# A change to a kernel

A Trainium2 kernel in raw Bass. Each change is traced through the code before it is run; then its result is given, and at the end why.

## The inputs

From the reference program:

~~~python
D_MODEL = 1024
BATCH = 1
SEQ = 512
DEPTH = 1
HEAD_DIM = 64
SWA_Q_HEADS = 8
SWA_KV_HEADS = 2
SWA_GROUP = SWA_Q_HEADS // SWA_KV_HEADS
WINDOW = 128
DIFF_HEADS = 4
DIFF_V_DIM = 2 * HEAD_DIM
SWA_WIDTH = SWA_Q_HEADS * HEAD_DIM
DIFF_WIDTH = DIFF_HEADS * DIFF_V_DIM
MIX_WIDTH = SWA_WIDTH + DIFF_WIDTH
QA_COLS = SWA_Q_HEADS * HEAD_DIM
KA_COLS = SWA_KV_HEADS * HEAD_DIM
VA_COLS = SWA_KV_HEADS * HEAD_DIM
QB_COLS = DIFF_HEADS * 2 * HEAD_DIM
KB_COLS = DIFF_HEADS * 2 * HEAD_DIM
VB_COLS = DIFF_HEADS * DIFF_V_DIM
IN_COLS = QA_COLS + KA_COLS + VA_COLS + QB_COLS + KB_COLS + VB_COLS
IN_SPLITS = (QA_COLS, QA_COLS + KA_COLS, QA_COLS + KA_COLS + VA_COLS,
             QA_COLS + KA_COLS + VA_COLS + QB_COLS,
             QA_COLS + KA_COLS + VA_COLS + QB_COLS + KB_COLS)
Q_BLOCK = 128
D_FF = 4 * D_MODEL
CONV_WIDTH = 3
EPS = 1e-6
N_HEADS = 16
ATTN_WIDTH = N_HEADS * HEAD_DIM
KV_LATENT = 128
IDX_HEADS = 8
IDX_DIM = 64
TOPK_MAX = 256
RNN_WIDTH = 1024
def setup_inputs(seed=0):
    out = dict(first_inputs(seed))
    for name, value in second_inputs(seed + 1).items():
        if name != "x":
            out[name + "_2"] = value
    return out
def setup_inputs(seed=0):
    import zlib
    import numpy as np
    out = dict(_drawn_inputs(seed))
    spreads = {}
    factors = {'diff_lq1': 8.0,
     'conv_b': 2.714,
     'norm_gain_2': 6.655,
     'b_merge_2': 37.799,
     'kv_norm_gain_2': 8.0,
     'idx_ln_gain_2': 8.0,
     'idx_ln_bias_2': 8.0,
     'conv_b_2': 24.26,
     'b_rg_a_2': 64.0,
     'b_rg_x_2': 64.0,
     'final_norm_gain_2': 31.111}
    for name, (base, spread) in spreads.items():
        noise = np.random.default_rng([zlib.crc32(name.encode()), seed]).standard_normal(out[name].shape)
        drawn = base * np.exp(spread * noise) if base else spread * noise
        out[name] = __import__('jax').numpy.asarray(drawn.astype(out[name].dtype))
    for name, factor in factors.items():
        out[name] = (out[name] * factor).astype(out[name].dtype)
    return out
~~~

## The kernel

This version passes the check below. Parts that the changes do not touch are left out, as marked.

~~~python
from contextlib import ExitStack
import concourse.bass as bass
from concourse import mybir
F32 = mybir.dt.float32
F32R = mybir.dt.float32r
I32 = mybir.dt.int32
ALU = mybir.AluOpType
ACT = mybir.ActivationFunctionType
AX_X = mybir.AxisListType.X
P = 128
S = 512
D = 1024
DC = D // P
NB = S // P
# ... lines 15 to 54 left out
def build(nc, panels, xT, cols_in, lamv_in, wi_in, rgw_in, uk_in, uv_in, outT):
    spill = nc.dram_tensor("x2_spill", (P, DC, S), F32, kind="Internal").ap()
    with ExitStack() as ctx:
# ... lines 58 to 68 left out
        XH = at("XH", [P, DC, S], 16, F32R)
        XL = at("XL", [P, DC, S], 32, F32R)
# ... lines 71 to 115 left out
        MD = at("MD", [P, 1152], 166)
# ... lines 117 to 141 left out
        PG = ctx.enter_context(nc.psum_tensor("PG", [P, 4, S], F32))
        PX = ctx.enter_context(nc.psum_tensor("PX", [P, 4, S], F32))
        BANKS = {"n2": [PX[:, 1, :], PX[:, 0, :], PX[:, 2, :], PG[:, 1, :], PX[:, 3, :], PG[:, 0, :]],
                 "n4": [PX[:, 0, :], PX[:, 1, :], PX[:, 2, :], PX[:, 3, :], PG[:, 0, :], PG[:, 1, :]]}
        for banks in BANKS.values():
            banks += banks[:2]
        TURN = {"n2": 0, "n4": 1}
# ... lines 149 to 178 left out
        SSB = small(NB)
        MSV = small(NB)
        MSR = small(NB)
        RTK = small(3 * NB)
# ... lines 183 to 197 left out
        dve_step = sem("dve_step")
        named = {}
        def once(name):
            if name not in named:
                named[name] = sem(name)
            return named[name]
# ... lines 204 to 223 left out
            sp.dma_start(RAW[:, 1, :], panels[1]).then_inc(raw_in[1], 16)
            sp.dma_start(LV[:], lamv_in).then_inc(loaded_lam, 16)
            with sp.Fori(1, NPANELS // 2) as i:
                for s in range(2):
                    sp.wait_ge(w_lo, i * 2 + (s - 1))
                    sp.dma_start(RAW[:, s, :], panels[bass.ds(i * 2 + s, 1), :, :].rearrange("a p n -> p (a n)"))\
                        .then_inc(raw_in[s], 16)
            for k in range(4):
                sp.wait_ge(once("out_ready"), 2 * k + 2)
                sp.dma_start(outT.rearrange("(c p) n -> p c n", p=P)[:, 2 * k:2 * k + 2, :], SQ2[:, 2 * k:2 * k + 2, :])\
                    .then_inc(stored, 16)
            sp.wait_ge(stored, 64)
        @block.gpsimd
        def _(pool):
            pool.memset(O1024[:], 1.0 / 1024).then_inc(consts, 1)
            pool.memset(IDN[:], 0.0).then_inc(consts, 1)
            pool.wait_ge(consts, 2)
            pool.affine_select(out=IDN[:], in_=IDN[:], compare_op=ALU.not_equal, fill=1.0, base=0,
                               pattern=[[-1, P]], channel_multiplier=1).then_inc(consts, 1)
            dist_i = PD[0][:, 0, :]
            pool.iota(EC[:].bitcast(I32), pattern=[[-1, S]], base=(NB - 1) * P, channel_multiplier=1).then_inc(consts, 1)
            pool.wait_ge(consts, 4)
            pool.tensor_copy(dist_i, EC[:].bitcast(I32)).then_inc(consts, 1)
            pool.wait_ge(consts, 5)
            pool.affine_select(out=EC[:], in_=dist_i, compare_op=ALU.is_ge, fill=FAR,
                               base=(NB - 1) * P, pattern=[[-1, S]], channel_multiplier=1).then_inc(consts, 1)
            pool.wait_ge(consts, 6)
            pool.affine_select(out=PD[1][:, 0, 0:256], in_=EC[:, 2 * P:], compare_op=ALU.is_ge, fill=FAR,
                               base=-1, pattern=[[1, 256]], channel_multiplier=-1).then_inc(consts, 1)
            pool.memset(O512[:], 1.0 / 512).then_inc(consts, 1)
            pool.memset(O128[:], 1.0 / 128).then_inc(consts, 1)
            for p in range(2, NPANELS):
                if LO_ON_DVE[p]:
                    continue
                s = p % 2
                pool.wait_ge(w_hi, p + 1)
                if LO_ON_DVE[p - 1]:
                    pool.wait_ge(w_lo, p)
                for q in range(4):
                    piece = slice(512 * q, 512 * q + 512)
                    ins = pool.tensor_tensor(WL[:, s].rearrange("p a b -> p (a b)")[:, piece], RAW[:, s, piece],
                                             WH[:, s].rearrange("p a b -> p (a b)")[:, piece].bitcast(F32), ALU.subtract)
# ... lines 266 to 272 stand in the diff
                order = [(m, c) for m in range(2) for c in range(DC)]
                if ready is not None:
                    order = [(m, c) for c in range(DC) for m in range(2)]
                for m, c in order:
                    if ready is not None and m == 0:
                        pe.wait_ge(ready[0], ready[1] + c + 1)
                    ms = slice(m * P, (m + 1) * P)
                    o = PG[:, 2 * s + m, :]
                    pe.matmul(o, WH[:, s, c, ms], xh[:, c, :], start=(c == 0), stop=False)
                    pe.matmul(o, WH[:, s, c, ms], xl[:, c, :], start=False, stop=False)
# ... lines 283 to 288 stand in the diff
                if piece == 0:
                    pe.wait_ge(w_lo, p + 1)
                    pe.wait_ge(evac, p - 1)
                passes = [(m, c, w, x) for m in range(2) for c in range(DC) for w, x in ((WH, XH), (WH, XL), (WL, XH))]
                for n in range(6 * piece, 6 * piece + 6):
                    m, c, w, x = passes[n]
                    mm = pe.matmul(PG[:, 2 * s + m, :], w[:, s, c, m * P:(m + 1) * P], x[:, c, :],
# ... lines 296 to 306 stand in the diff
            def mean_square(name, parts, bank=1, warm=0):
                for k, (signal, value, tile) in enumerate(parts):
                    if warm and k == 2:
                        keep_warm(8)
                    pe.wait_ge(signal, value)
                    mm = pe.matmul(PX[:, bank, :], O1024[:], tile, start=(k == 0), stop=(k == len(parts) - 1))
                mm.then_inc(once(name + "_sum"), 1)
            def keep_warm(n):
                for _ in range(n):
                    pe.matmul(PX[:, 3, 0:P], O1024[:], O1024[:], start=True, stop=True)
            def gemm_sums(name, norm, src, xh=XH, xl=XL, ready=None):
                gemm(name, xh, xl, ready)
                acc, sq = once(norm + "_acc"), once(norm + "_sq")
                mean_square(norm, [(acc, 1, src[:, 0, :]), (acc, 1, src[:, 1, :]), (sq, 4, src[:, 6, :]), (sq, 4, src[:, 7, :])],
                            warm=1)
                if name != "out2":
# ... lines 323 to 331 stand in the diff
                pe.wait_ge(w_lo, p + 1)
                if half == 0:
                    pe.wait_ge(evac, p - 2)
                for t in range(NB):
                    o = PG[:, (t + 2) % NB, :] if f else PX[:, t, :]
                    ts = slice(t * P, (t + 1) * P)
                    for c in range(4):
                        wh, wl = (w[:, p % 2].rearrange("p a b -> p (a b)")[:, c * S:(c + 1) * S] for w in (WH, WL))
                        ah, al = (a[:, q % 2, 4 * half + c, ts] for a in (AH, AL))
                        pe.matmul(o, ah, wh, start=(half == 0 and c == 0), stop=False)
                        pe.matmul(o, al, wh, start=False, stop=False)
                        mm = pe.matmul(o, ah, wl, start=False, stop=(half == 1 and c == 3))
                    if half == 1 and t < NB - 1:
                        mm.then_inc(once("dn_tile"), 1)
                mm.then_inc(panel_done, 1)
            def turn_back(norm, y, c, tiles):
                for t in tiles:
                    o = BANKS[norm][c][:, t * P:(t + 1) * P]
                    src = y[:, t, c * P:(c + 1) * P]
                    mm = pe.matmul(o, src, DG[:, t, :], start=True, stop=True)
                if NB - 1 in tiles:
                    mm.then_inc(once("tok_turned"), 1)
            def turn_all(norm, y, last_out):
                pe.wait_ge(once("tok_factor"), 4 * TURN[norm] + 2)
                for c in range(4):
                    turn_back(norm, y, c, (0, 1))
                pe.wait_ge(once("tok_factor"), 4 * TURN[norm] + 3)
                for c in range(4):
                    turn_back(norm, y, c, (2,))
                turn_back(norm, y, 4, (0, 1, 2))
                last_out()
                turn_back(norm, y, 5, (0, 1, 2))
                pe.wait_ge(once("tok_factor"), 4 * TURN[norm] + 4)
                for c in range(6):
                    turn_back(norm, y, c, (3,))
            def turn_rest(norm, y, new):
                def chunk_done(c):
                    pe.wait_ge(once(new), c + 1)
                    turn_back(norm, y, 6 + c, range(NB))
                return chunk_done
            pe.wait_ge(consts, 3)
            pe.wait_ge(raw_in[0], 16)
# ... lines 374 to 380 left out
            def fill_piece(n):
                k, piece = divmod(n, 8)
                m, quarter = divmod(piece, 4)
# ... lines 384 to 391 left out
                for c in (2 * quarter, 2 * quarter + 1):
                    for w, x in ((WH, XH), (WH, XL), (WL, XH)):
                        mm = pe.matmul(PX[:, 2, :], w[:, s, c, m * P:(m + 1) * P], x[:, c, :],
                                       start=(c == 0 and w is WH and x is XH), stop=(c == DC - 1 and w is WL))
# ... lines 396 to 401 left out
            def out_pass(o, p, t, c, c0, xh_first=False):
                s = p % 2
                wh, wl = (w[:, s].rearrange("p a b -> p (a b)")[:, (c - c0) * S:(c - c0 + 1) * S] for w in (WH, WL))
                xh, xl = (x[:, c, t * P:(t + 1) * P] for x in (XH, XL))
                pe.matmul(o, xh, wh, start=(c == c0), stop=False)
                pe.matmul(o, xl, wh, start=False, stop=False)
                return pe.matmul(o, xh, wl, start=False, stop=(c == c0 + 3))
# ... lines 409 to 548 left out
            turn_all("n2", Y4, lambda: pe.wait_ge(evac, FIRST["out1"][0] + 4))
            def unit_turn(pre, src, u, qb, maps):
# ... lines 551 to 553 left out
                for m in range(maps):
                    for kb in range(qb + 1):
                        mm = pe.transpose(PX[:, m, kb * P:(kb + 1) * P], src[u % 3][:, m, kb * P:(kb + 1) * P], IDN[:])
                mm.then_inc(once(pre + "_turned"), 1)
            gemm_norm("up0", "n3", SQY, "x2_split", chunk_done=turn_rest("n2", Y4, "x2_new"))
            gemm("up1")
            for q, nxt in enumerate(["up2", "up3", None, None]):
# ... lines 561 to 563 left out
                if nxt:
                    gemm(nxt)
            turn_all("n4", F4, lambda: pe.wait_ge(evac, FIRST["dn3"][0] + 4))
            def w_idx():
                pe.wait_ge(once("wi_split"), 2)
                for c in range(DC):
                    o = PX[0:8, 0, :]
                    pe.matmul(o, WIH[:, c, :], XH[:, c, :], start=(c == 0), stop=False)
                    pe.matmul(o, WIL[:, c, :], XH[:, c, :], start=False, stop=False)
                    mm = pe.matmul(o, WIH[:, c, :], XL[:, c, :], start=False, stop=(c == DC - 1))
# ... lines 574 to 588 left out
            gemm_norm("in2a", "n5", SQF, "x3_split", {1: w_idx, 2: kv_sums, 3: ln_sums, 4: turns},
                      turn_rest("n4", F4, "x3_new"))
# ... lines 591 to 603 left out
            gemm("xr")
            p0 = FIRST["rg"][0]
            pe.wait_ge(loaded_b2, 48)
            for t in range(4):
# ... lines 608 to 614 left out
                one_panel(p0 + 2 * t, p0 % 2)
                one_panel(p0 + 2 * t + 1, (p0 + 1) % 2)
            gemm("wr", RH, RL, ready=(once("rg_lo"), 0))
            def filler(u):
                k, piece = divmod(u, 8)
                m, quarter = divmod(piece, 4)
# ... lines 621 to 629 left out
                for c in (2 * quarter, 2 * quarter + 1):
                    for w, x in ((WH, XH), (WH, XL), (WL, XH)):
                        mm = pe.matmul(PX[:, 2, :], w[:, s, c, m * P:(m + 1) * P], x[:, c, :],
                                       start=(c == 0 and w is WH and x is XH), stop=(c == DC - 1 and w is WL))
# ... lines 634 to 672 left out
            one_panel(FIRST["ga"][0], FIRST["ga"][0] % 2)
# ... lines 674 to 698 left out
            for k in range(1, 4):
                one_panel(FIRST["mga"][0] + k, (FIRST["mga"][0] + k) % 2)
            gemm("ap", RH, OLO, ready=(once("o_split"), 0))
            gemm_sums("out2", "n6", GA, ready=(once("m_split"), 0))
        @block.scalar
        def _(act):
            step_ = Count(act_step)
# ... lines 706 to 721 left out
            def hi_squares(name, norm, dst, src):
                p0 = FIRST[name][0]
                for k in range(4):
# ... lines 725 to 728 left out
                    act.activation(dst[:, 2 * k:2 * k + 2, :], src[:, 2 * k:2 * k + 2, :], ACT.Square)\
                        .then_inc(once(norm + "_sq"), 1)
            def factor(name, dst, bank=1, count=1):
# ... lines 732 to 734 left out
                step_(act.activation(dst, PX[:, bank, :], ACT.Ln, bias=EPST))
                act.wait_ge(act_step, step_.n)
                act.activation(dst, dst, ACT.Exp, scale=-0.5).then_inc(once(name + "_r"), 1)
            def half_squares(norm, y, t, f, dump):
                act.activation(dump[:, 4 * f + t, :], y[:, t, f * S:(f + 1) * S], ACT.Square,
                               accum_out=(SSB if f else SSA)[:, t:t + 1]).then_inc(once("tok_sum"), 1)
            def token_factors(norm, y, last_out, dump, ahead):
                for t in range(NB):
                    if t < 3:
                        act.wait_ge(once("tok_y"), 3 * TURN[norm] + t + 1)
                    else:
                        act.wait_ge(*last_out)
                    half_squares(norm, y, t, 1, dump)
                    if t == 0:
                        act.wait_ge(once("tok_half"), TURN[norm] + 1)
                    act.wait_ge(once("tok_sum"), 8 * TURN[norm] + 5 + t)
                    act.activation(MSR[:, t:t + 1], SSB[:, t:t + 1], ACT.Sqrt, bias=MSV[:, t:t + 1], scale=1.0 / 1024)\
                        .then_inc(once("tok_root"), 1)
                hi_ahead(ahead)
            def squares(name, dst, src):
                for k in range(4):
                    act.activation(dst[:, 2 * k:2 * k + 2, :], src[:, 2 * k:2 * k + 2, :], ACT.Square)\
                        .then_inc(once(name + "_sq"), 1)
            def split(name, ready, src, cname=None, dst=XH, tiles=range(DC)):
                for c in tiles:
                    if ready is not None:
                        act.wait_ge(once(ready), c + 1)
                    if cname is None:
                        act.activation(dst[:, c, :], src[:, c, :], ACT.Copy).then_inc(once(name), 1)
                    else:
                        act.activation(dst[:, c, :], src[:, c, :], ACT.Copy, scale=col(cname, c)).then_inc(once(name), 1)
# ... lines 766 to 769 left out
            for k in range(4):
                act.wait_ge(loaded_x[k], 16)
                for c in (2 * k, 2 * k + 1):
                    act.activation(XH[:, c, :], XT[:, c, :], ACT.Copy, scale=col("attn_pre", c)).then_inc(once("x1_hi"), 1)
# ... lines 774 to 819 left out
            def mix_hi(k, tiles=None):
                for c in tiles or [3 + k]:
                    act.wait_ge(once("mix_y"), c + 1)
                    act.activation(XH[:, c, :], MIX[:, c, :], ACT.Copy).then_inc(once("mix_hi"), 1)
# ... lines 824 to 853 left out
            for t in range(NB):
                if t % 2 == 0:
                    act.wait_ge(*((once("y1_out"), 1) if t == 0 else (evac, FIRST["out1"][0] + 3)))
                half_squares("n2", Y4, t, 0, SQY)
            token_factors("n2", Y4, (evac, FIRST["out1"][0] + 4), SQY, FIRST["out1"][0] + 3)
# ... lines 859 to 904 left out
            for t in range(NB):
                if t % 2 == 0:
                    act.wait_ge(*((once("f_out"), 1) if t == 0 else (evac, p0 + 2)))
                half_squares("n4", F4, t, 0, SQF)
            hi_ahead(p0 + 2)
            token_factors("n4", F4, (evac, p0 + 4), SQF, p0 + 3)
# ... lines 911 to 962 left out
            for t in range(4):
# ... lines 964 to 970 left out
                for m in range(2):
                    step_(act.activation(r_[:, m, :], PX[:, m, :], ACT.Tanh, bias=HALF_B[:, 2 * t + m:2 * t + m + 1], scale=0.5))
# ... lines 973 to 978 left out
                act.wait_ge(act_step, step_.n)
# ... lines 980 to 1065 left out
        def _(dve):
            step_ = Count(dve_step)
            def link(ins):
                step_(ins)
                dve.wait_ge(dve_step, step_.n)
            def add_pairs(name, sq, last):
                for k in range(1, last + 1):
                    dve.wait_ge(once(name + "_sq"), k + 1)
                    ins = dve.tensor_tensor(sq[:, 0:2, :], sq[:, 0:2, :], sq[:, 2 * k:2 * k + 2, :], ALU.add)
                    if k < last:
                        link(ins)
                ins.then_inc(once(name + "_acc"), 1)
            def split(name, hi_name, src, cname=None, dh=XH, dl=XL, tiles=range(DC)):
                for c in tiles:
                    dve.wait_ge(once(hi_name), c + 1)
                    if cname is None:
                        ins = dve.tensor_tensor(dl[:, c, :], src[:, c, :], dh[:, c, :].bitcast(F32), ALU.subtract)
                    else:
                        ins = dve.scalar_tensor_tensor(out=dl[:, c, :], in0=src[:, c, :], scalar=col(cname, c),
# ... lines 1085 to 1093 left out
            def lo_ahead(p):
                if p + 2 < NPANELS and LO_ON_DVE[p + 2]:
                    if not LO_ON_DVE[p + 1]:
                        dve.wait_ge(w_lo, p + 2)
                    lo(p % 2, p + 3)
            def evac_sums(name, norm, sq, out):
                p0 = FIRST[name][0]
                for k in range(4):
                    dve.wait_ge(panel_done, p0 + k + 1)
                    out(k, psum_of(p0 + k), k % 2).then_inc(evac, 1)
                    lo_ahead(p0 + k)
                    if k == 2:
                        add_pairs(norm, sq, 2)
# ... lines 1107 to 1133 left out
            step_(dve.tensor_scalar(SUBLN, col("subln", 0), 1.0 - LAMBDA_INIT, None, ALU.mult))
            dve.wait_ge(loaded_lam, 16)
            for k in range(2):
                dve.tensor_tensor_reduce(out=R[:, k * HD:(k + 1) * HD], in0=LV[:, 2 * k, :], in1=LV[:, 2 * k + 1, :], scale=1.0,
                                         scalar=0.0, op0=ALU.mult, op1=ALU.add, accum_out=LDOT[:, k:k + 1])\
                    .then_inc(once("lam_dot"), 1)
            lru = col("lru", 0, 8)
            link(dve.tensor_scalar(SP[:, 0:8], lru, -1.0, None, ALU.mult))
            dve.tensor_tensor(SP[:, 0:8], SP[:, 0:8], lru, ALU.max).then_inc(once("lru_abs"), 1)
            step_(dve.tensor_scalar(NSK, col("sinks", 0, 8), -1.0, None, ALU.mult))
# ... lines 1144 to 1147 left out
            link(dve.tensor_scalar(LDOT[:, 0:1], LDOT[:, 0:1], LAMBDA_INIT, None, ALU.add))
            link(dve.tensor_tensor(LAM, LDOT[:, 0:1], LDOT[:, 1:2], ALU.subtract))
            dve.wait_ge(once("lru_exp"), 1)
            link(dve.tensor_scalar(SP[:, 0:8], SP[:, 8:16], 2.0, None, ALU.add))
            link(dve.reciprocal(SP[:, 0:8], SP[:, 0:8]))
            link(dve.tensor_tensor(SP[:, 0:8], SP[:, 0:8], SP[:, 8:16], ALU.mult))
            link(dve.tensor_tensor(SP[:, 8:16], SP[:, 0:8], SP[:, 0:8], ALU.mult))
            link(dve.tensor_scalar(SP[:, 16:24], SP[:, 8:16], 1.0 / 17, 1.0 / 15, ALU.mult, ALU.add))
            for d in (13, 11, 9, 7, 5, 3, 1):
                link(dve.tensor_tensor(SP[:, 16:24], SP[:, 16:24], SP[:, 8:16], ALU.mult))
                link(dve.tensor_scalar(SP[:, 16:24], SP[:, 16:24], 1.0 / d, None, ALU.add))
            link(dve.tensor_tensor(SP[:, 16:24], SP[:, 16:24], SP[:, 0:8], ALU.mult))
            link(dve.tensor_scalar(SP[:, 8:16], lru, -1.0, 0.0, ALU.mult, ALU.max))
            link(dve.scalar_tensor_tensor(out=SP[:, 0:8], in0=SP[:, 16:24], scalar=2.0, in1=SP[:, 8:16],
                                          op0=ALU.mult, op1=ALU.add))
            step_(dve.tensor_scalar(NEG_SP4, SP[:, 0:8], -4.0, None, ALU.mult))
            step_(dve.tensor_scalar(HALF_B, COL[:, COLS["b_rg_a"]:COLS["b_rg_a"] + 16], 0.5, None, ALU.mult))
            step_(dve.tensor_scalar(HALF_M, COL[:, COLS["b_merge"]:COLS["b_merge"] + 16], 0.5, None, ALU.mult))
            link(dve.tensor_scalar(POS_SP4, SP[:, 0:8], 4.0, None, ALU.mult))
            dve.wait_ge(once("n1_r"), 1)
            dve.wait_ge(once("q_scales"), 8)
            for k in range(3):
                dve.wait_ge(panel_done, k + 1)
                if k < 2:
                    for t in range(2):
                        ins = dve.scalar_tensor_tensor(out=PROJ[:, 2 * k + t, :], in0=PG[:, 2 * (k % 2) + t, :],
                                                       scalar=QSC[:, 2 * k + t:2 * k + t + 1], in1=R[:],
                                                       op0=ALU.mult, op1=ALU.mult)
                else:
                    ins = dve.tensor_tensor(two(PROJ, k), psum_of(k), rr(), ALU.mult)
                ins.then_inc(evac, 1)
            def att_logits(w):
# ... lines 1180 to 1187 left out
                for m in range(2):
# ... lines 1189 to 1192 left out
                    dve.tensor_tensor_reduce(out=PD[s][:, m, 0:n], in0=dist, in1=PG[:, 2 * (w % 2) + m, 0:n],
                                             scale=-slope, scalar=first, op0=ALU.add, op1=ALU.min,
                                             accum_out=NM3[:, 2 * s + m:2 * s + m + 1]).then_inc(once("att_logits"), 1)
            def att_probs(w):
# ... lines 1197 to 1199 left out
                link(dve.reciprocal(den, den))
# ... lines 1201 to 1204 left out
                else:
                    n = (qb + 1) * P
                    link(dve.tensor_scalar(RTL, den[:, 1:2], LAM, None, ALU.mult))
                    link(dve.tensor_scalar(PD[s][:, 1, 0:n], PD[s][:, 1, 0:n], RTL, None, ALU.mult))
                    ins = dve.scalar_tensor_tensor(out=PD[s][:, 0, 0:n], in0=PD[s][:, 0, 0:n], scalar=den[:, 0:1],
                                                   in1=PD[s][:, 1, 0:n], op0=ALU.mult, op1=ALU.subtract)
                ins.then_inc(once("att_probs"), 1)
            def fill1_out(k, m):
# ... lines 1213 to 1217 left out
                if 6 <= tile < 10:
                    ins = dve.scalar_tensor_tensor(out=PROJ[:, tile, :], in0=PX[:, 2, :], scalar=SCALE / SLOPES_1[2 + tile],
                                                   in1=R[:], op0=ALU.mult, op1=ALU.mult)
                else:
                    ins = dve.tensor_tensor(PROJ[:, tile, :], PX[:, 2, :], R[:], ALU.mult)
# ... lines 1223 to 1235 left out
                for c in tiles or [3 + k]:
                    dve.scalar_tensor_tensor(out=MIX[:, c, :], in0=MIX[:, c, :],
                                             scalar=col("swa_out", c) if k == 0 else SUBLN,
                                             in1=MR[:], op0=ALU.mult, op1=ALU.mult).then_inc(once("mix_y"), 1)
            def mix_lo(k, tiles=None):
                for c in tiles or [3 + k]:
                    dve.wait_ge(once("mix_hi"), c + 1)
                    dve.tensor_tensor(XL[:, c, :], MIX[:, c, :], XH[:, c, :].bitcast(F32), ALU.subtract)\
                        .then_inc(once("mix_split"), 1)
            def diff_out(h):
                dve.wait_ge(once("diff_pv"), h + 1)
                dve.tensor_copy(MIX[:, 4 + h, :], PX[:, 3, :]).then_inc(once("diff_out"), 1)
            dve.wait_ge(once("distances"), 2)
            att_logits(0)
            att_logits(1)
            att_probs(0)
            for w in range(32):
                if w % 2 == 1 and w <= 23:
                    fill1_out(w // 4, 0 if w % 4 == 1 else 1)
                if w >= 24:
                    low_out(w - 24)
                if w + 2 < 32:
                    att_logits(w + 2)
                if w + 1 < 32:
                    att_probs(w + 1)
                if w % NB == 1 and w >= 5:
                    swa_out(w // NB - 1) if w <= 17 else diff_out(w // NB - 5)
                if w in (20, 21):
                    mix_scale(0, (2 * w - 40, 2 * w - 39))
                if w >= 24 and w % NB == 0:
                    mix_scale((w - 20) // NB)
                if w == 22:
                    mix_lo(0, range(4))
                if w >= 25 and w % NB == 1:
                    mix_lo((w - 21) // NB)
            mix_scale(3)
            diff_out(3)
            mix_lo(3)
            mix_scale(4)
            mix_lo(4)
            def first_half(norm):
# ... lines 1277 to 1288 stand in the diff
            dve.wait_ge(panel_done, p + 1)
# ... lines 1290 to 1295 stand in the diff
                else:
# ... lines 1297 to 1306 stand in the diff
                        dve.wait_ge(once("tok_turned"), 8 * TURN[norm] + c + 1)
                        dve.scalar_tensor_tensor(out=XT[:, c, :], in0=BANKS[norm][c], scalar=col(cname, c),
                                                 in1=XT[:, c, :], op0=ALU.mult, op1=ALU.add).then_inc(once(new), 1)
                    if c >= 1:
                        k = c - 1
                        dve.wait_ge(once(hi_name), k + 1)
                        dve.scalar_tensor_tensor(out=XL[:, k, :], in0=XT[:, k, :], scalar=col(gain, k),
                                                 in1=XH[:, k, :].bitcast(F32), op0=ALU.mult, op1=ALU.subtract)\
                            .then_inc(once(lo_name), 1)
                lo_ahead(ahead)
            post("n2", "attn_post", "x2_new", "x2_hi", "x2_split", "ffn_pre", FIRST["out1"][0] + 3)
            add_pairs("n3", SQY, 3)
            dve.wait_ge(once("n3_r"), 1)
            def up(q):
                p0 = FIRST[f"up{q}"][0]
                def one(buf, c):
                    return buf[:, q % 2, c, :] if isinstance(c, int) else \
                        buf[:, q % 2, bass.ds(c, 1), :].rearrange("p a n -> p (a n)")
                def a_mult(n, b):
                    dve.wait_ge(once("tanh"), n)
                    link(dve.scalar_tensor_tensor(out=Z[:, b, :], in0=Z[:, b, :], scalar=1.0, in1=C[:, b, 0, :],
                                                  op0=ALU.add, op1=ALU.mult))
                    dve.scalar_tensor_tensor(out=Z[:, b, :], in0=Z[:, b, :], scalar=0.5, in1=C[:, b, 1, :],
                                             op0=ALU.mult, op1=ALU.mult).then_inc(once("a_ready"), 1)
                def a_lo(c, n, b):
                    dve.wait_ge(once("a_hi"), n)
                    dve.tensor_tensor(one(AL, c), Z[:, b, :], one(AH, c).bitcast(F32), ALU.subtract)\
                        .then_inc(once("a_lo"), 1)
                def panel(i, b, first):
                    p = i * 2 + (p0 + b)
                    c = i * 2 + b
                    n = c + 8 * q
                    dve.wait_ge(panel_done, p + 1)
                    dve.tensor_tensor(U[:, b], psum_of(p0 + b), rr(), ALU.mult).then_inc(evac, 1)
                    if not first:
                        a_mult(n, 1 - b)
                    lo((p0 + b) % 2, p + 3)
                    dve.wait_ge(evac, p + 1)
                    dve.wait_ge(once("conv0"), n + 1)
                    for m in range(2):
                        step_(dve.scalar_tensor_tensor(out=C[:, b, m, 1:], in0=U[:, b, m, 0:S - 1], scalar=col("cw1", n + 32 * m),
                                                       in1=C[:, b, m, 1:], op0=ALU.mult, op1=ALU.add))
                    dve.wait_ge(dve_step, step_.n)
                    for m in range(2):
                        step_(dve.scalar_tensor_tensor(out=C[:, b, m, 2:], in0=U[:, b, m, 0:S - 2], scalar=col("cw0", n + 32 * m),
                                                       in1=C[:, b, m, 2:], op0=ALU.mult, op1=ALU.add))
                    dve.wait_ge(dve_step, step_.n)
                    link(dve.scalar_tensor_tensor(out=Z[:, b, :], in0=C[:, b, 0, :], scalar=0.044715, in1=C[:, b, 0, :],
                                                  op0=ALU.mult, op1=ALU.mult))
                    dve.scalar_tensor_tensor(out=Z[:, b, :], in0=Z[:, b, :], scalar=1.0, in1=C[:, b, 0, :],
                                             op0=ALU.add, op1=ALU.mult).then_inc(once("inner"), 1)
                    if not first:
                        a_lo(c - 1, n, 1 - b)
                panel(0, 0, True)
                panel(0, 1, False)
                base, per = step_.n, 12
                with dve.Fori(1, 4) as i:
                    step_.n = i * per + (base - per)
                    panel(i, 0, False)
                    panel(i, 1, False)
                step_.n = base + 3 * per
                a_mult(8 * q + 8, 1)
                a_lo(7, 8 * q + 8, 1)
            up(0)
            up(1)
            def down_out(q):
                p0 = FIRST[f"dn{q}"][0]
                for k in range(4):
                    f, half = divmod(k, 2)
                    if half == 1:
                        for m in range(2):
                            if m == 0:
                                dve.wait_ge(once("dn_tile"), 6 * q + 3 * f + 2)
                            else:
                                dve.wait_ge(panel_done, p0 + k + 1)
                            src = PG[:, 2 - 2 * m:4 - 2 * m, :] if f else PX[:, 2 * m:2 * m + 2, :]
                            dst = F4[:, 2 * m:2 * m + 2, f * S:(f + 1) * S]
                            if q == 0:
                                ins = dve.tensor_scalar(dst, src, 1.0, None, ALU.mult)
                            else:
                                ins = dve.tensor_tensor(dst, src, dst, ALU.add)
                            ins.then_inc(evac, 1)
                    lo((p0 + k) % 2, p0 + k + 3)
            def down_last():
                p0 = FIRST["dn3"][0]
                for k in range(2):
                    if k == 1:
                        for m in range(2):
                            if m == 0:
                                dve.wait_ge(once("dn_tile"), 20)
                            else:
                                dve.wait_ge(panel_done, p0 + 2)
                            dst = F4[:, 2 * m:2 * m + 2, 0:S]
# ... lines 1400 to 1405 stand in the diff
                    else:
# ... lines 1407 to 1416 stand in the diff
            up(3)
            down_out(2)
            down_last()
            post("n4", "ffn_post", "x3_new", "x3_hi", "x3_split", "norm2", FIRST["dn3"][0] + 3)
            add_pairs("n5", SQF, 3)
            dve.wait_ge(once("n5_r"), 1)
            p0 = FIRST["in2a"][0]
            for t in range(7):
                if t == 1:
                    dve.wait_ge(once("wi_hi"), 1)
                    dve.tensor_tensor(WIL[:], WIR[:], WIH[:].bitcast(F32), ALU.subtract).then_inc(once("wi_split"), 2)
                dve.wait_ge(panel_done, p0 + t + 1)
                dst = CKV[:] if t == 0 else two(QI, t - 1) if t < 3 else two(QT, t - 3)
                dve.tensor_tensor(dst, psum_of(p0 + t), rr(), ALU.mult).then_inc(evac, 1)
                if t == 2:
                    dve.wait_ge(once("wx_ready"), 1)
                    dve.scalar_tensor_tensor(out=WXT[0:8, :], in0=PX[0:8, 0, :], scalar=IDX_HEADS ** -0.5 * HD ** -0.5,
                                             in1=R[0:8, :], op0=ALU.mult, op1=ALU.mult).then_inc(once("wxt"), 1)
                    dve.wait_ge(once("ln_mean"), 1)
                    dve.wait_ge(evac, p0 + 1)
                    dve.scalar_tensor_tensor(out=KC[:], in0=PX[:, 3, :], scalar=-1.0, in1=CKV[:, 1, :],
                                             op0=ALU.mult, op1=ALU.add).then_inc(once("ln_x"), 1)
                    dve.wait_ge(once("kv_r"), 1)
                    dve.scalar_tensor_tensor(out=CKV[:, 0, :], in0=CKV[:, 0, :], scalar=col("kv_norm", 0), in1=CSQ[:, 0, :],
                                             op0=ALU.mult, op1=ALU.mult).then_inc(once("kv_done"), 1)
                if t == 4:
                    dve.wait_ge(once("ln_r"), 1)
                    dve.wait_ge(once("ln_x"), 1)
                    link(dve.scalar_tensor_tensor(out=KC[:], in0=KC[:], scalar=col("ln_g", 0), in1=CSQ[:, 1, :],
                                                  op0=ALU.mult, op1=ALU.mult))
                    dve.tensor_scalar(CKV[:, 1, :], KC[:], col("ln_b", 0), None, ALU.add).then_inc(once("ki_done"), 1)
                    dve.wait_ge(once("qi_hi"), 1)
                    dve.wait_ge(evac, p0 + 3)
                    dve.tensor_tensor(QIL[:], QI[:], QIH[:].bitcast(F32), ALU.subtract).then_inc(once("idx_split"), 1)
                if t == 6:
                    dve.wait_ge(once("ki_hi"), 1)
                    dve.wait_ge(once("ki_done"), 1)
                    dve.tensor_tensor(KIL[:], CKV[:, 1, :], KIH[:].bitcast(F32), ALU.subtract).then_inc(once("idx_split"), 1)
                if t == 5:
                    dve.wait_ge(once("wx_turned"), 1)
                    link(dve.tensor_scalar(WX, PX[:, 3, 0:32], 1.0, None, ALU.mult))
            OFF = {1: 0, 2: 256, 3: 640}
            for u in range(24):
                qb, j = u // 8 + 1, u % 8
                n = (qb + 1) * P
                acc = MD[:, OFF[qb]:OFF[qb] + n]
                if j == 0:
                    link(dve.tensor_scalar(acc, EC[:, (3 - qb) * P:], 1e29, -3e38, ALU.is_ge, ALU.mult))
                dve.wait_ge(once("idx_relu"), u + 1)
                dve.scalar_tensor_tensor(out=acc, in0=RLU[:, u % 2, 0:n], scalar=WX[:, 8 * qb + j:8 * qb + j + 1],
                                         in1=acc, op0=ALU.mult, op1=ALU.add).then_inc(once("idx_acc"), 1)
                dve.wait_ge(once("idx_acc"), u + 1)
            def settled():
                dve.wait_ge(dve_step, step_.n)
                dve.memset(WORD, 0.0)
            def topk_round():
                blocks = [(M8[:, 8 * qb - 8:8 * qb], MD[:, OFF[qb]:OFF[qb] + (qb + 1) * P]) for qb in (1, 2, 3)]
                for m8, w in blocks:
                    step_(dve.max(m8, w))
                settled()
                for m8, w in blocks:
                    step_(dve.match_replace(out=w, in_to_replace=m8, in_values=w, imm_value=-3.3e38))
                settled()
            def rg_conv(t):
                xc = XC[:, t % 2]
                dve.wait_ge(once("rg_conv0"), 2 * t + 2)
                for d in (1, 2, 3):
                    for m in range(2):
                        ins = dve.scalar_tensor_tensor(out=xc[:, m, d:], in0=XR[:, 2 * t + m, 0:S - d],
                                                       scalar=col("rw", (3 - d) * 8 + 2 * t + m), in1=xc[:, m, d:],
                                                       op0=ALU.mult, op1=ALU.add)
                        step_(ins) if d < 3 else ins.then_inc(once("rg_conv"), 1)
                    if d < 3:
                        dve.wait_ge(dve_step, step_.n)
            p0 = FIRST["xr"][0]
            for t in range(4):
                dve.wait_ge(panel_done, p0 + t + 1)
                dve.tensor_tensor(two(XR, t), psum_of(p0 + t), rr(), ALU.mult).then_inc(evac, 1)
                lo_ahead(p0 + t)
# ... lines 1496 to 1509 left out
            def mr_out(t):
                dve.wait_ge(panel_done, p0 + 2 * t + 2)
                dve.tensor_tensor(two(GA, t), psum_of(p0 + 1), rr(), ALU.mult).then_inc(evac, 1)
                lo_ahead(p0 + 2 * t + 1)
            for t in range(4):
# ... lines 1515 to 1525 left out
                dve.scalar_tensor_tensor(out=i_, in0=i_, scalar=1.0, in1=xc, op0=ALU.add, op1=ALU.mult)\
                    .then_inc(once("rg_ix"), 1)
                dve.wait_ge(once("rg_a"), t + 1)
                link(dve.tensor_tensor(m_, a_, a_, ALU.mult))
                dve.wait_ge(once("rg_tanh"), t + 1)
                dve.scalar_tensor_tensor(out=m_, in0=m_, scalar=1.0, in1=r_, op0=ALU.add, op1=ALU.mult)\
# ... lines 1532 to 1535 left out
                link(dve.scalar_tensor_tensor(out=i_, in0=i_, scalar=0.5, in1=m_, op0=ALU.mult, op1=ALU.mult))
                dve.wait_ge(panel_done, p0 + 2 * t + 1)
                dve.tensor_tensor(two(GR, t), psum_of(p0), rr(), ALU.mult).then_inc(evac, 1)
                for m in range(2):
                    step_(dve.tensor_tensor_scan(out=XR[:, 2 * t + m, :], data0=a_[:, m, :], data1=i_[:, m, :],
                                                 initial=0.0, op0=ALU.mult, op1=ALU.add))
                dve.wait_ge(evac, p0 + 2 * t + 1)
                dve.wait_ge(once("rg_tg"), t + 1)
                link(dve.scalar_tensor_tensor(out=GR[:, tt, :], in0=r_, scalar=1.0, in1=GR[:, tt, :],
                                              op0=ALU.add, op1=ALU.mult))
                lo_ahead(p0 + 2 * t)
# ... lines 1547 to 1551 left out
            for t in range(4):
                dve.wait_ge(panel_done, p0 + t + 1)
                dve.wait_ge(once("mr_sg"), t + 1)
                dve.scalar_tensor_tensor(out=two(M2, t), in0=two(GA, t), scalar=1.0, in1=psum_of(p0 + t),
                                         op0=ALU.add, op1=ALU.mult).then_inc(evac, 1)
            dve.tensor_scalar(NEC[:], EC[:, 3 * P:], -1.0, None, ALU.mult).then_inc(once("md_done"), 1)
            link(dve.tensor_scalar(MD[:], MD[:], -3.2e38, -FAR, ALU.is_ge, ALU.mult))
# ... lines 1559 to 1574 left out
            def silu_ga(k):
                dve.wait_ge(once("sig_ga"), k + 1)
                dve.wait_ge(evac, FIRST["ga"][0] + k + 1)
                dve.scalar_tensor_tensor(out=two(GA, k), in0=SGA[:], scalar=1.0, in1=two(GA, k),
                                         op0=ALU.add, op1=ALU.mult).then_inc(once("silu_ga"), 1)
            def mla_logits(u):
# ... lines 1581 to 1587 left out
                for m in range(2):
                    dve.tensor_tensor_reduce(out=PM[s][:, m, 0:n], in0=dist, in1=PG[:, 2 * (u % 2) + m, 0:n],
                                             scale=1.0, scalar=-3e38, op0=ALU.add, op1=ALU.max,
# ... lines 1591 to 1594 left out
            def mla_probs(u, qb):
# ... lines 1596 to 1598 left out
                link(dve.reciprocal(den, den))
# ... lines 1600 to 1635 left out
            for t in range(4):
# ... lines 1637 to 1640 left out
                dve.scalar_tensor_tensor(out=SG[:], in0=MGA[t][:], scalar=1.0, in1=psum_of(p0 + t),
                                         op0=ALU.add, op1=ALU.mult).then_inc(evac, 1)
                dve.wait_ge(evac, p0 + t + 1)
                dve.tensor_tensor(two(M2, t), two(M2, t), SG[:], ALU.add).then_inc(once("m_ready"), 2)
# ... lines 1645 to 1650 left out
            evac_sums("out2", "n6", GA, lambda k, ps, b: dve.scalar_tensor_tensor(
                out=two(M2, k), in0=ps, scalar=0.5, in1=two(XT, k), op0=ALU.mult, op1=ALU.add))
# ... lines 1653 to 1720 left out
~~~

## The check

Each version is built for the chip and then run in the instruction-level simulator with its race detector on. The run must end, and the outputs must be finite and agree with the reference within bounds. A version can fail by a data race, a semaphore race, a deadlock, NaN or inf, wrong values, a read of memory that it has not written, or a refusal by the build. The simulator fills memory that was never written with NaN and refuses most reads of bytes that still belong to an earlier tile.

## Change 1, to the kernel above

~~~diff
--- before.py
+++ after.py
@@ -266,7 +266,7 @@
                 ins.then_inc(w_lo, 1)
         @block.tensor
         def _(pe):
-            def one_panel(p, s, xh=XH, xl=XL, ready=None, chunk_done=None):
+            def one_panel(p, s, xh=XH, xl=XL, ready=None, chunk_done=None, quarter_done=None):
                 pe.wait_ge(w_lo, p + 1)
                 if not (isinstance(p, int) and p < 2):
                     pe.wait_ge(evac, p - 1)
@@ -283,6 +283,8 @@
                     mm = pe.matmul(o, WL[:, s, c, ms], xh[:, c, :], start=False, stop=(c == DC - 1))
                     if chunk_done is not None and m == 1 and c < 2:
                         chunk_done(c)
+                    if quarter_done is not None and (m, c) == (0, 3):
+                        quarter_done()
                 mm.then_inc(panel_done, 1)
             def panel_piece(p, piece):
                 s = p % 2
@@ -296,11 +298,12 @@
                                    start=(n % 24 == 0), stop=(n % 24 == 23))
                 if piece == 7:
                     mm.then_inc(panel_done, 1)
-            def gemm(name, xh=XH, xl=XL, ready=None, after={}, chunk_done=None):
+            def gemm(name, xh=XH, xl=XL, ready=None, after={}, chunk_done=None, quarter={}):
                 p0, _ = FIRST[name]
-                peeled = 1 + max([-1, *after, 0 if ready else -1, 1 if p0 == 0 else -1])
+                peeled = 1 + max([-1, *after, *quarter, 0 if ready else -1, 1 if p0 == 0 else -1])
                 for k in range(peeled):
-                    one_panel(p0 + k, (p0 + k) % 2, xh, xl, ready if k == 0 else None, chunk_done if k == 0 else None)
+                    one_panel(p0 + k, (p0 + k) % 2, xh, xl, ready if k == 0 else None, chunk_done if k == 0 else None,
+                              quarter.get(k))
                     if k in after:
                         after[k]()
                 pairs(pe, name, lambda p, k, b, i: one_panel(p, (p0 + peeled + b) % 2, xh, xl), peeled)
@@ -323,9 +326,11 @@
                     keep_warm(30)
             def gemm_norm(name, norm, src, ready, more={}, chunk_done=None):
                 acc = once(norm + "_acc")
-                gemm(name, ready=(once(ready), 0),
-                     after={0: lambda: mean_square(norm, [(acc, 1, src[:, 0, :]), (acc, 1, src[:, 1, :])]), **more},
-                     chunk_done=chunk_done)
+                sums = {0: lambda: mean_square(norm, [(acc, 1, src[:, 0, :]), (acc, 1, src[:, 1, :])])}
+                if chunk_done is None:
+                    gemm(name, ready=(once(ready), 0), after={**sums, **more})
+                else:
+                    gemm(name, ready=(once(ready), 0), after=more, chunk_done=chunk_done, quarter={1: sums[0]})
             def down_panel(q, k):
                 p = FIRST[f"dn{q}"][0] + k
                 f, half = divmod(k, 2)
@@ -1277,12 +1282,13 @@
                 dve.wait_ge(once("tok_sum"), 8 * TURN[norm] + NB)
                 dve.tensor_scalar(MSV, SSA, 1.0 / 1024, EPS, ALU.mult, ALU.add).then_inc(once("tok_half"), 1)
             def token_factor(norm, t):
-                v, r = MSV[:, t:t + 1], [RTK[:, 3 * t + k:3 * t + k + 1] for k in range(3)]
+                r = [RTK[:, 3 * t + k:3 * t + k + 1] for k in range(3)]
+                dve.wait_ge(once("tok_sum"), 8 * TURN[norm] + NB + t + 1)
+                step_(dve.scalar_tensor_tensor(out=r[2], in0=SSB[:, t:t + 1], scalar=1.0 / 1024, in1=MSV[:, t:t + 1],
+                                               op0=ALU.mult, op1=ALU.add))
                 dve.wait_ge(once("tok_root"), 4 * TURN[norm] + t + 1)
                 link(dve.reciprocal(r[0], MSR[:, t:t + 1]))
-                link(dve.scalar_tensor_tensor(out=v, in0=SSB[:, t:t + 1], scalar=1.0 / 1024, in1=v,
-                                              op0=ALU.mult, op1=ALU.add))
-                link(dve.scalar_tensor_tensor(out=r[1], in0=r[0], scalar=v, in1=r[0], op0=ALU.mult, op1=ALU.mult))
+                link(dve.scalar_tensor_tensor(out=r[1], in0=r[0], scalar=r[2], in1=r[0], op0=ALU.mult, op1=ALU.mult))
                 link(dve.tensor_scalar(r[1], r[1], -0.5, 1.5, ALU.mult, ALU.add))
                 dve.tensor_scalar(DG[:, t, :], IDN[:], r[0], r[1], ALU.mult, ALU.mult).then_inc(once("tok_factor"), 1)
             p = FIRST["out1"][0] + 2
@@ -1290,6 +1296,7 @@
             for k in range(2):
                 dve.tensor_tensor(Y4[:, 2 * k:2 * k + 2, 0:S], PG[:, 2 * k:2 * k + 2, :], two(Y1, k), ALU.add)\
                     .then_inc(evac if k else once("y1_out"), 1)
+            lo_ahead(p)
             for t in range(NB):
                 if t < 3:
                     dve.wait_ge(once("y1_tile"), t + 1)
@@ -1297,10 +1304,12 @@
                     dve.wait_ge(panel_done, p + 2)
                 dve.tensor_tensor(Y4[:, t, S:], PX[:, (0, 2, 3)[t], :] if t < 3 else PG[:, 0, :], PROJ[:, 14 + t, :], ALU.add)\
                     .then_inc(once("tok_y") if t < 3 else evac, 1)
-                if t == 0:
+                if t == 1:
                     first_half("n2")
-                    lo_ahead(p)
-                token_factor("n2", t)
+                if t in (1, 2):
+                    token_factor("n2", t - 1)
+            token_factor("n2", 2)
+            token_factor("n2", 3)
             def post(norm, cname, new, hi_name, lo_name, gain, ahead):
                 for c in range(DC + 1):
                     if c < DC:
@@ -1400,6 +1409,7 @@
                             dve.tensor_tensor(dst, PX[:, 2 * m:2 * m + 2, :], dst, ALU.add)\
                                 .then_inc(evac if m else once("f_out"), 1 + m)
                     lo((p0 + k) % 2, p0 + k + 3)
+                lo_ahead(p0 + 2)
                 for t in range(NB):
                     if t < 3:
                         dve.wait_ge(once("dn_tile"), 22 + t)
@@ -1407,10 +1417,12 @@
                         dve.wait_ge(panel_done, p0 + 4)
                     dst = F4[:, t, S:]
                     dve.tensor_tensor(dst, PG[:, (t + 2) % NB, :], dst, ALU.add).then_inc(once("tok_y") if t < 3 else evac, 1 + t // 3)
-                    if t == 0:
+                    if t == 1:
                         first_half("n4")
-                        lo_ahead(p0 + 2)
-                    token_factor("n4", t)
+                    if t in (1, 2):
+                        token_factor("n4", t - 1)
+                token_factor("n4", 2)
+                token_factor("n4", 3)
             down_out(0)
             up(2)
             down_out(1)
~~~

### Trace

1. The hunks, in order.
- `one_panel` gains `quarter_done`, called after pass (m, c) = (0, 3), before `panel_done`.
- `gemm` gains `quarter` and peels far enough to cover its keys.
- `gemm_norm`: with `chunk_done`, the `mean_square` into PX bank 1 moves from after panel 0 to inside panel 1 (`up0`, `in2a`).
- `token_factor`: the biased mean goes into `r[2]` = RTK[3t+2] instead of over MSV[t]. It is formed before the `tok_root` wait, after a new `tok_sum` wait, and by `step_` rather than `link`.
- The out1 tail: `lo_ahead(p)` moves before the tile loop, `first_half("n2")` moves to t == 1, and token factors trail by one tile.
- `down_last`: the same moves for n4.

2. Peeling. For `up0`, `after` is {} and `quarter` is {1: ...}, so peeled = 1 + max(-1, 1, 0, ...) = 2. Panel 1 is peeled with `ready` None, and its order is m-major, so (0, 3) occurs once. For `in2a`, `after` has keys 1 to 4 and peeled is 5, as before. Panels outside the peel get no quarter. The counts close.

3. Can the sum inside panel 1 deadlock? It waits for `n3_acc`, produced by `add_pairs("n3", SQY, 3)` after `post`. `post` needs `tok_turned` up to 8, which `turn_rest` supplies in panel 0, plus the hi signals of ScalarE. Panel 1 itself waits for `w_lo` p+1. Its lo part, if on VectorE, is made by `lo_ahead(ahead)` with ahead = out1+3, so panel out1+5 = up0+1. That call is the last line of `post`, ahead of `add_pairs`. Its evac wait, `evac >= p-1`, asks only for panels before `up0`. No cycle is formed. The same holds for `in2a` with dn3+3.

4. Does the sum collide in PX bank 1? In n2, `BANKS` has PX[:,1] for chunks 0 and 6; in n4 for chunks 1 and 7. VectorE reads all of them in `post` before `add_pairs`, whose `_acc` increment the sum awaits. The open groups of panel 1 are in PG banks, so `start=True` in PX bank 1 clears bits in another bank only. `w_idx` in `in2a` still comes after panel 1 and uses PX bank 0. This closes at `pe.wait_ge(signal, value)`.

5. The moved `lo_ahead(p)`, p = out1+2. It rewrites slot p%2 of WL, which PE finished with panel p, and `dve.wait_ge(panel_done, p + 1)` stands before the first evacuation. Could the needed hi part now come too late? In the old order `lo_ahead` already preceded the t=1 evacuation that ScalarE needs for its second `tok_y`, and the `hi_ahead` in `token_factors` comes only after all four tiles, so the hi part for p must come earlier. In n4 it is printed: `hi_ahead(p0 + 2)` stands before `token_factors`, after half squares that need only `evac` p0+2, which VectorE has given. No new cycle appears there; for n2 the line itself is left out.

6. Progress of the tile loops, n2 (TURN 0). VectorE: tile 0 gives `tok_y` 1; tile 1 gives `tok_y` 2; then `first_half` waits `tok_sum >= 4`, met by the four f=0 squares; it gives `tok_half` 1. ScalarE at t=0: waits `tok_y` 1, squares f=1 (`tok_sum` 5), waits `tok_half` 1, waits `tok_sum` 5, roots. Then VectorE factor 0, tile 2, factor 1, tile 3, factor 2, factor 3. Tile 3 waits only for `panel_done`, whose matmuls precede `turn_all`. No cycle. In n4 the values are `tok_sum` 12 and 13, `tok_half` 2, and the same holds.

7. Banks in `turn_all`. After `tok_factor` 2, n2 writes PX1, PX0, PX2, PG1; VectorE has read PX0 (tile 0) and PX2 (tile 1) earlier in its stream. PX3 (chunk 4) follows `tok_factor` 3, emitted after tile 2's read. PG0 follows `last_out`. In n4, PG0 (tile 2) is read before factor 2 and PG1 sits behind the evac wait. These close.

8. `token_factor`'s new buffer. RTK has 3*NB = 12 columns and the last index is 3*3+2 = 11, in bounds. `r[2]` is written by a `step_` before `link(dve.reciprocal(...))`; `link` waits for the running count, which includes both. So the `scalar=r[2]` read is ordered. SSB[t] comes from ScalarE and is ordered by `dve.wait_ge(once("tok_sum"), 8 * TURN[norm] + NB + t + 1)`. For n2, t=0 that is 5, the f=1 square's increment.

9. Who orders the read of MSV[t] as `in1`? It is written by VectorE itself in `first_half`:
`dve.tensor_scalar(MSV, SSA, 1.0 / 1024, EPS, ALU.mult, ALU.add).then_inc(once("tok_half"), 1)`.
That is not a `link`; its own increment is on `tok_half`. In the old code the first reader stood behind `tok_root >= 1`. ScalarE increments that only after `act.wait_ge(once("tok_half"), TURN[norm] + 1)`, so the write was complete.
In the new code the reader stands behind `tok_sum >= 5` alone. ScalarE runs `half_squares(norm, y, t, 1, dump)` with its `tok_sum` increment before `if t == 0: act.wait_ge(once("tok_half"), ...)`. So `tok_sum` 5 says nothing about `tok_half`.

10. Does anything else stand between? At t == 1 VectorE issues the tile 1 evacuation, `first_half("n2")`, then `token_factor("n2", 0)`. Between the MSV write and the `scalar_tensor_tensor` are only the `tok_sum` wait and list building. No `dve_step` wait falls there, and MSV's write is not counted in `step_`. `tok_sum` 5 depends on `tok_y` 1, given one tile earlier, so the wait may already be met. Is program order on VectorE enough? The Trainium skill's VectorE page says its DRAIN does not make a same-engine read-after-write safe: without a semaphore or an intervening op, consecutive ops on small columns read stale. The kernel guards such pairs, for example `dve.wait_ge(evac, p + 1)` after the write of U. The suspicion stands.

11. Other readers. For t=1 to 3 the MSV read follows factor 0's wait on `tok_root`, which implies `tok_half`. ScalarE's bias read is still behind `tok_half`. The n4 rewrite of MSV waits `tok_sum` 12, after all n2 roots in ScalarE's order, and n2's own VectorE readers were completed through `link`. The n4 factor 0 repeats the n2 fault.

12. Weighing. The PE move, the bank reuse and the loop order close. The fault met first is the read of MSV[:, 0:1] in `token_factor("n2", 0)`, straight after VectorE's own write in `first_half("n2")`, with no wait on `tok_half` or anything implying it. The missing edge is absent on every schedule. The forecast is that the race detector reports an unordered write and read of MSV.

Verdict before the run: it fails with a data race (chance of passing: 5 in 100).

### Result

The version failed with a data race.

~~~text
RaceCondition: Single-core race (core 0)
READ(SM_129) without proper synchronization with prior op WRITE(SM_129) which is DVE instruction #403, but this READ is only synchronized with DVE instructions through #401.
Prior Instruction I-7703 : DVE TensorScalarPtr wait:S[tok_sum]>=4 out=[dt.float32@SM_129_set+201:[[240, 128], [1, 4]]] in=[dt.float32@SM_129_set+193:[[240, 128], [1, 4]], 0.0009765625, 0.000001] op0=AluOpType.mult reverse0=False op1=AluOpType.add reverse1=False apply_transpose=False is_tensor_scalar_addr=False is_scalar_tensor_tensor=False is_tensor_tensor_scan=False negate_second_output=False  update:S[tok_half]++1
Current Instruction I-7705 : DVE TensorScalarPtr wait:S[tok_sum]>=5 out=[dt.float32@SM_129_set+211:[[240, 128], [1, 1]]] in=[dt.float32@SM_129_set+197:[[240, 128], [1, 1]], 0.0009765625, dt.float32@SM_129_set+201:[[240, 128], [1, 1]]] op0=AluOpType.mult reverse0=False op1=AluOpType.add reverse1=False apply_transpose=False is_tensor_scalar_addr=False is_scalar_tensor_tensor=True is_tensor_tensor_scan=False negate_second_output=False  update:S[dve_step]++1
~~~

## Trying a fix

Steps 9 and 10 found this. SM_129 offset 201 is MSV: I-7703 is the write in `first_half("n2")` that increments `tok_half`, and I-7705 reads MSV[:, 0:1] behind `tok_sum` >= 5. A completion wait belongs in `first_half`, which also covers n4.

~~~diff
--- before.py
+++ after.py
@@ -1282,4 +1282,5 @@
                 dve.wait_ge(once("tok_sum"), 8 * TURN[norm] + NB)
                 dve.tensor_scalar(MSV, SSA, 1.0 / 1024, EPS, ALU.mult, ALU.add).then_inc(once("tok_half"), 1)
+                dve.wait_ge(once("tok_half"), TURN[norm] + 1)
             def token_factor(norm, t):
                 r = [RTK[:, 3 * t + k:3 * t + k + 1] for k in range(3)]
~~~

VectorE now waits for its own MSV write before any token factor reads it. The totals are 1 for n2 and 2 for n4, the same that ScalarE awaits, and the increment stands before the wait, so no cycle forms. No `dve_step` count changes. The remaining risk is a fault that the first race hid, in the left-out `hi_ahead` lines or the sum moved into panel 1; the traced bank reuse makes it small. Chance of passing: 88 in 100.

The patched version passed the check.

The run confirms in the simulator, though not on a chip, that the added wait closes the race on MSV and that no second fault lay behind it. It cures the fault: the wait adds only the missing edge, directly before the first reader in both norms, and every hunk of the change stays. Just before the `step_` in `token_factor` would serve as well. The hunks passed together; none was tested alone.

## Why change 1 failed

The deciding rule is in the message: a read on the same engine must be synchronized with the write before it. Before the change, the reader's `tok_root` wait carried the write's completion through ScalarE's `tok_half` wait. The `link` on the reciprocal, a VectorE instruction later than the write, stood before the reader too.

The Trainium skill's VectorE page measured stale reads of small columns used as the next op's scalar and of a tile's tail. This read is a one-column tensor input of the next op, so chip harm is likely, not run.

The trace in hindsight. Steps 9 and 10 decided it. The recount agrees: 8*0 + 4 + 0 + 1 = 5, and 8*1 + 4 = 12 for n4's first half. The n4 repeat named in step 11 is not shown by the failing run, which stopped at n2; the patched version waits for 2 there. It keeps the `gemm_norm`, `lo_ahead` and RTK changes, so its pass settles in the simulator, for all hunks together, the doubts of steps 3 to 8. Step 5 rested for n2 on a left-out ScalarE line, and said so. For n4 it named no wait that keeps the moved `lo_ahead(p0 + 2)` behind the matmuls of panel `p0 + 2`: the `panel_done` waits printed before it in `down_last` reach only `p0 + 2`, which is panel `p0 + 1`, and the body of `lo` is left out. That ordering rests on left-out lines and on the pass.

To carry over. When an op is moved ahead of a wait, check whether that wait also carried, directly or through another engine, the completion of an earlier write on the op's own engine that the op reads.
